# A change to a kernel

A Trainium2 kernel in raw Bass. Each change is traced through the code before it is run; then its result is given, and at the end why.

## The inputs

From the reference program:

~~~python
D_MODEL = 1024
BATCH = 1
SEQ = 512
DEPTH = 2
EXPAND = 2
D_INNER = EXPAND * D_MODEL
HEAD_DIM = 64
ROPE_THETA = 500000.0
ROPE_DIM = HEAD_DIM // 4
BLOCK = 128
EPS = 1e-6
DA_WIDTH = D_INNER // 2
DA_VDIM = 2 * HEAD_DIM
DA_HEADS = DA_WIDTH // DA_VDIM
HG_WIDTH = D_INNER - DA_WIDTH
HG_EXPAND = 128
HG_HEADS = HG_WIDTH // HG_EXPAND
HG_CHUNK = 64
SW_HEADS = D_INNER // HEAD_DIM
SW_KV_HEADS = SW_HEADS // 8
SW_WINDOW = 128
N_EVEN = (DEPTH + 1) // 2
N_ODD = DEPTH // 2
EVEN_SIZES = (DA_WIDTH, DA_WIDTH, DA_WIDTH, DA_WIDTH,
              HG_WIDTH, HG_WIDTH, HG_WIDTH, HG_WIDTH, HG_WIDTH)
ODD_SIZES = (D_INNER, SW_KV_HEADS * HEAD_DIM, SW_KV_HEADS * HEAD_DIM, D_INNER)
EVEN_IN = sum(EVEN_SIZES)
ODD_IN = sum(ODD_SIZES)
kernel_name = "hybrid_diffattn_hgrn2_swa_encoder"
_drawn_inputs = setup_inputs
def setup_inputs(seed: int = 0) -> dict:
    key = jax.random.key(seed)
    ks = jax.random.split(key, 16)
    f32 = jnp.float32
    nrm = lambda k, shp, sc: jax.random.normal(k, shp, f32) * sc
    return {
        "x": nrm(ks[0], (BATCH, SEQ, D_MODEL), 1.0),
        "norm_even": 1.0 + nrm(ks[1], (N_EVEN, D_MODEL), 0.02),
        "w_in_even": nrm(ks[2], (N_EVEN, D_MODEL, EVEN_IN), D_MODEL ** -0.5),
        "lambda_qk": nrm(ks[3], (N_EVEN, 4, HEAD_DIM), 0.1),
        "subln_w": 1.0 + nrm(ks[4], (N_EVEN, DA_VDIM), 0.02),
        "hgrn_norm_w": 1.0 + nrm(ks[5], (N_EVEN, HG_EXPAND), 0.02),
        "hgrn_lb_logits": nrm(ks[6], (2, N_EVEN, HG_WIDTH), 0.5),
        "w_out_even": nrm(ks[7], (N_EVEN, D_INNER, D_MODEL), D_INNER ** -0.5),
        "norm_odd": 1.0 + nrm(ks[8], (N_ODD, D_MODEL), 0.02),
        "w_in_odd": nrm(ks[9], (N_ODD, D_MODEL, ODD_IN), D_MODEL ** -0.5),
        "sink_logits": nrm(ks[10], (N_ODD, SW_HEADS), 0.5),
        "w_out_odd": nrm(ks[11], (N_ODD, D_INNER, D_MODEL), D_INNER ** -0.5),
        "final_norm": 1.0 + nrm(ks[12], (D_MODEL,), 0.02),
    }
def setup_inputs(seed=0):
    import zlib
    import numpy as np
    out = dict(_drawn_inputs(seed))
    spreads = {}
    factors = {'norm_even': 3.165,
     'lambda_qk': 8.0,
     'subln_w': 8.0,
     'hgrn_norm_w': 6.455,
     'norm_odd': 8.0,
     'sink_logits': 8.0,
     'final_norm': 2.893}
    for name, (base, spread) in spreads.items():
        noise = np.random.default_rng([zlib.crc32(name.encode()), seed]).standard_normal(out[name].shape)
        drawn = base * np.exp(spread * noise) if base else spread * noise
        out[name] = __import__('jax').numpy.asarray(drawn.astype(out[name].dtype))
    for name, factor in factors.items():
        out[name] = (out[name] * factor).astype(out[name].dtype)
    return out
~~~

## The kernel

This version passes the check below. Parts that the changes do not touch are left out, as marked.

~~~python
from contextlib import ExitStack
import numpy as np
import concourse.bass as bass
from concourse import mybir
ALU = mybir.AluOpType
ACT = mybir.ActivationFunctionType
AX_X = mybir.AxisListType.X
F32 = mybir.dt.float32
F32R = mybir.dt.float32r
BF16 = mybir.dt.bfloat16
U8 = mybir.dt.uint8
P = 128
SEQ = 512
DM = 1024
# ... lines 15 to 30 left out
EXP_LOG = "natural_log_exp_and_others"
# ... lines 32 to 34 left out
    def __init__(self, sem, per=0, lead=0, unit=1):
        self.sem, self.per, self.lead, self.unit = sem, per, lead, unit
    def at(self, h, n):
        return self.unit * (self.lead + self.per * h + n)
# ... lines 39 to 55 left out
        sem = lambda s: Count(ctx.enter_context(nc.semaphore(f"{name}_{s}")))
        self.squared, self.added, self.summed = map(sem, ("squared", "added", "summed"))
# ... lines 58 to 80 left out
class Unscaled:
    def __init__(self, nc, ctx, name, xT, w, hH, hL):
        sem = lambda s: Count(ctx.enter_context(nc.semaphore(f"{name}_{s}")))
        self.high, self.low = map(sem, ("high", "low"))
        self.xT, self.w, self.hH, self.hL = xT, w, hH, hL
    def split_high(self, act, k, of=None):
        of = self.xT[:, k] if of is None else of
        act.activation(self.hH[:, k], of, ACT.Copy, scale=self.w[:, k:k + 1]).then_inc(self.high.sem, 1)
    def split_low(self, dve, k, of=None):
        of = self.xT[:, k] if of is None else of
        dve.wait_ge(self.high.sem, self.high.at(0, k + 1))
        dve.scalar_tensor_tensor(out=self.hL[:, k], in0=of, scalar=self.w[:, k:k + 1],
                                 in1=self.hH[:, k].bitcast(F32), op0=ALU.mult,
                                 op1=ALU.subtract).then_inc(self.low.sem, 1)
class Handover:
    def __init__(self, nc, ctx, xT, wn, ones, eps, rstd):
# ... lines 97 to 106 left out
        self.third_high, self.third_low = (Count(ctx.enter_context(nc.semaphore(f"third_weights_{part}")))
                                           for part in ("high", "low"))
    def project(self, pe, w_hi, w_lo, bank, tiles):
        for k in tiles:
            pe.wait_ge(self.raw.low.sem, self.raw.low.at(0, k + 1))
# ... lines 112 to 114 left out
def even_layer(nc, w_raw, w_hi, w_lo, wn, rstd, xT, eye, ones, rope, eps, x, w_in, w_out, norm, lam, subln, hgw,
               rope_d, levels_d, eye_d, w_in_next, norm_next, over):
    with ExitStack() as ctx:
        sb = lambda name, shape, dt=F32: ctx.enter_context(nc.sbuf_tensor(name, shape, dt))
        sem = lambda name, *a, **k: Count(ctx.enter_context(nc.semaphore(name)), *a, **k)
# ... lines 120 to 161 left out
        S = [Bank(nc, ctx, "score0", 10, 0), Bank(nc, ctx, "score1", 10, 0)]
# ... lines 163 to 183 left out
        summed = sem("decays_summed", 2 * NC)
# ... lines 185 to 206 left out
        SECTION = {1: 5, 2: 6, 3: 7, 4: 4, 5: 8, 6: 3, 7: 0, 8: 1, 9: 2}
# ... lines 208 to 244 left out
        def _(sp):
            def load_x(a, i):
                part = x[2 * a * P:2 * (a + 1) * P, 2 * i * P:2 * (i + 1) * P].rearrange("(t p) d -> p t d", p=P)
                sp.dma_start(x_tiles[a][:, :, 2 * i * P:2 * (i + 1) * P], part).then_inc(x_landed[i].sem, DMA)
            def load_half(first, count):
                part, col = slice(first, first + 4), SECTION[7] * DM
                sp.dma_start(w_raw[0][:, part], w_cols[:, part, col:col + P]).then_inc(count.sem, DMA)
# ... lines 252 to 278 left out
            def move_q(h):
# ... lines 280 to 283 left out
                for c in range(2):
                    for part in range(2):
                        sp.dma_start(qs[HD * part:HD * part + HD, c, :].bitcast(F32),
                                     parts[HD * c:HD * c + HD, part, :].bitcast(F32)).then_inc(q_moved.sem, DMA)
# ... lines 288 to 313 left out
            def iteration(h, first, last):
# ... lines 315 to 317 left out
                if not last:
# ... lines 319 to 323 left out
                if not last:
# ... lines 325 to 341 left out
        def _(pe):
            pe.sem_inc(O.full.sem, 1)
            pe.sem_inc(W.full.sem, 1)
            def turn_x(k):
# ... lines 346 to 349 left out
                if k == 6:
                    pe.wait_ge(raw.low.sem, raw.low.at(0, 1))
# ... lines 352 to 363 left out
            def proj(h, n, first=0, end=KT):
                bank, use = bank_of(n)
                if n == -2 and first == 0:
                    pe.wait_ge(half_low.sem, half_low.at(0, 1))
                elif first == 0 or n == -2 and first <= 4 < end:
                    pe.wait_ge(w_low.sem, w_low.at(h, n))
                if first == 0:
                    if bank.free.due(h, use - 1):
                        pe.wait_ge(bank.free.sem, bank.free.at(h, use - 1))
                s = (n + 2) % 3
                for k in range(first, end):
                    if n == -2:
                        pe.wait_ge(raw.low.sem, raw.low.at(0, k + 1))
                    mm = split_product(pe, bank[:], w_hi[s][:, k], w_lo[s][:, k], hH[:, k], hL[:, k],
                                       k == 0, k == KT - 1)
                if end == KT:
                    mm.then_inc(bank.full.sem, 1)
# ... lines 381 to 519 left out
            def iteration(h, first, last):
# ... lines 521 to 546 left out
                if last:
# ... lines 548 to 618 left out
        def _(act):
            for i in range(2):
                part = x[2 * P:4 * P, 2 * i * P:2 * (i + 1) * P].rearrange("(t p) d -> p t d", p=P)
                act.dma_start(x_tiles[1][:, :, 2 * i * P:2 * (i + 1) * P], part).then_inc(x_landed[i].sem, DMA)
                if i == 0:
                    act.dma_start(eye[:], eye_d).then_inc(eye_landed.sem, DMA)
            act.preload_act_table_set(EXP_LOG)
            def keep_first_x():
                act.wait_ge(x_turned.sem, x_turned.at(0, 1))
                act.wait_ge(raw.low.sem, raw.low.at(0, 1))
                act.activation(xT[:, 0], XB[0][:], ACT.Copy).then_inc(x_kept[0].sem, 1)
            def keep_last_x(k):
                act.wait_ge(raw.low.sem, raw.low.at(0, KT))
# ... lines 632 to 635 left out
            def high(h, n):
                s = (n + 2) % 3
                act.wait_ge(w_in_sem[s].sem, w_in_sem[s].at(h, (n + 2) // 3))
                bank, use = bank_of(n - 3)
                if bank.full.due(h, use):
                    act.wait_ge(bank.full.sem, bank.full.at(h, use))
                act.activation(w_hi[s][:], w_raw[s][:], ACT.Copy).then_inc(w_high.sem, 1)
            def high_out(h, m):
# ... lines 644 to 646 left out
                elif O.full.due(h, 5):
# ... lines 648 to 711 left out
            def silu(h, n, into):
                bank, use = bank_of(n)
                act.wait_ge(bank.free.sem, bank.free.at(h, use))
                act.activation(into[:], into[:], ACT.Silu).then_inc(opened.sem, 1)
# ... lines 716 to 768 left out
            high(0, -1)
# ... lines 770 to 774 left out
            high(0, 0)
            rms.root(act, T)
            high(0, 1)
            act.wait_ge(lam_steps.sem, lam_steps.at(0, 2))
            act.activation(lam_e, lam_e, ACT.Exp).then_inc(lam_steps.sem, 1)
            high(0, 2)
# ... lines 781 to 784 left out
            def iteration(h, first, last, second=False):
                high(h, 3)
                soften(h, 0)
                high(h, 4)
# ... lines 789 to 798 left out
                high(h, 5)
# ... lines 800 to 805 left out
                high(h, 6)
# ... lines 807 to 809 left out
                high(h, 7)
# ... lines 811 to 817 left out
                if not first:
                    weigh_second(h, 3)
                    high(h, 8)
                silu(h, 4, query)
                silu(h, 5, gate_h)
# ... lines 823 to 827 left out
                if last:
# ... lines 829 to 831 left out
                silu(h, 6, gate_a)
                act.preload_act_table_set(EXP_LOG)
                if not first and not last:
                    keep_mix(h, 3)
                    keep_turned(h, 0)
                if not first and not last:
                    high_out(h, 0)
                if last:
                    end_of_last(h)
                    return
                if not first:
                    high(h, 9)
# ... lines 844 to 849 left out
                if first:
                    high(h, 8)
                root(h, 7, 2)
                if first:
                    high_out(h, 0)
                    high(h, 9)
# ... lines 856 to 859 left out
                high(h, 10)
                near_decays(h, 4)
                high(h, 11)
# ... lines 863 to 897 left out
        def _(dve):
# ... lines 899 to 948 left out
            def maxima(h, t):
                for c in range(2):
                    i = 2 * t + c
                    if t == 0 and S[c].free.due(h, -2):
                        dve.wait_ge(S[c].free.sem, S[c].free.at(h, -2))
                    dve.wait_ge(S[c].full.sem, S[c].full.at(h, t + 1))
                    dve.tensor_reduce(neg_max[:, i:i + 1], S[c][:], AX_X, ALU.max,
                                      negate=True).then_inc(neg_peak.sem, 1)
# ... lines 957 to 959 left out
            def weigh(h, t):
                b = weight[:, 2 * t + 1:2 * t + 2]
                dve.wait_ge(S[0].free.sem, S[0].free.at(h, t + 1))
                dve.wait_ge(S[1].free.sem, S[1].free.at(h, t + 1))
                if mixing.due(h, 4 * t):
                    dve.wait_ge(mixing.sem, mixing.at(h, 4 * t))
                dve.reciprocal(weight[:, 2 * t:2 * t + 2], row_sum[:, 2 * t:2 * t + 2]).then_inc(mixing.sem, 1)
                dve.wait_ge(mixing.sem, mixing.at(h, 4 * t + 1))
                dve.tensor_tensor(b, b, lam_t, ALU.mult).then_inc(mixing.sem, 1)
# ... lines 969 to 989 left out
            def gate_and_split(h, m):
# ... lines 991 to 999 left out
                elif final(h) and m == 0:
                    dve.wait_ge(PB[2].full.sem, PB[2].full.at(h, 2))
                elif O.full.due(h, -1 if m else 5):
# ... lines 1003 to 1006 left out
            def rotate(h, n):
                bank, use = bank_of(n)
                i = 0 if n == 7 else 5
                dve.wait_ge(bank.full.sem, bank.full.at(h, use))
                if roped.due(h, i):
                    dve.wait_ge(roped.sem, roped.at(h, i))
                dve.tensor_tensor(turned[:, 0], bank[:], rope[:, 0], ALU.mult).then_inc(roped.sem, 1)
                dve.stream_shuffle(turned[:, 1], bank[:], SWAP).then_inc(bank.free.sem, 1)
                dve.wait_ge(bank.free.sem, bank.free.at(h, use))
                dve.tensor_tensor(turned[:, 1], turned[:, 1], rope[:, 1], ALU.mult).then_inc(roped.sem, 1)
                dve.wait_ge(roped.sem, roped.at(h, i + 2))
                dve.tensor_tensor(turned[:, 0], turned[:, 0], turned[:, 1], ALU.add).then_inc(roped.sem, 1)
                dve.wait_ge(roped.sem, roped.at(h, i + 3))
                moved, count = (k_moved, 0) if n == 7 else (q_moved, 4)
                if moved.due(h, count):
                    dve.wait_ge(moved.sem, moved.at(h, count))
                if n == 7:
                    dve.tensor_scalar(parts[:, 0], turned[:, 0], SCALE, None, ALU.mult).then_inc(roped.sem, 1)
                    dve.wait_ge(roped.sem, roped.at(h, i + 4))
                    dve.scalar_tensor_tensor(out=parts[:, 1], in0=turned[:, 0], scalar=SCALE,
                                             in1=parts[:, 0].bitcast(F32), op0=ALU.mult,
                                             op1=ALU.subtract).then_inc(roped.sem, 1)
                else:
                    dve.tensor_copy(parts[:, 0], turned[:, 0]).then_inc(roped.sem, 1)
                    dve.wait_ge(roped.sem, roped.at(h, i + 4))
                    dve.tensor_tensor(parts[:, 1], turned[:, 0], parts[:, 0].bitcast(F32),
                                      ALU.subtract).then_inc(roped.sem, 1)
# ... lines 1034 to 1100 left out
            def low(h, n):
                s = (n + 2) % 3
                dve.wait_ge(w_high.sem, w_high.at(h, n))
                dve.tensor_tensor(w_lo[s][:], w_raw[s][:], w_hi[s][:].bitcast(F32),
                                  ALU.subtract).then_inc(w_low.sem, 1)
# ... lines 1106 to 1136 left out
            low(0, -1)
# ... lines 1138 to 1141 left out
            low(0, 0)
            first_lambda()
            scale_rope()
            rotate(-1, 7)
            low(0, 1)
            rotate(-1, 8)
            scale_vt(0, 0, 0)
            low(0, 2)
            last_lambda()
            scale(0, 1, keys[:, 0])
            def iteration(h, first, last, second=False):
                low(h, 3)
                gates(h, 0)
                scale(h, 2, keys[:, 1])
                low(h, 4)
                if second:
                    square_lows(h, 1)
                if first or second:
                    maxima(h, 0)
                gates(h, 1)
                if not first and not second:
                    maxima(h, 0)
                    square_lows(h, 1)
                weigh(h, 0)
                scale_vt(h, 3, 1 if first else 0)
                mixes(h, 0)
                if not first:
                    low(h, 5)
                maxima(h, 1)
                if first:
                    low(h, 5)
# ... lines 1173 to 1175 left out
                weigh(h, 1)
                both_keys(h)
                mixes(h, 1)
                low(h, 6)
                shift_keys(h)
                maxima(h, 2)
                far_differences(h)
                weigh(h, 2)
                maxima(h, 3)
                mixes(h, 2)
                if not first:
                    add_out(h, range(0, 2))
                    weigh(h, 3)
                scale(h, 4, query[:])
                scale(h, 5, gate_h[:])
                if first:
                    weigh(h, 3)
                if first:
                    low(h, 7)
# ... lines 1195 to 1197 left out
                if not first:
                    low(h, 7)
                    low(h, 8)
# ... lines 1201 to 1205 left out
                if last:
# ... lines 1207 to 1217 left out
                if not first:
                    low(h, 9)
# ... lines 1220 to 1226 left out
                if first:
                    low(h, 8)
                    low_out(h, 0)
                    low(h, 9)
# ... lines 1231 to 1237 left out
                if first:
# ... lines 1239 to 1241 left out
                    low(h, 10)
                    rotate(h, 7)
                    place_level(h, 3)
                    near_scale(h, 5)
                    low(h, 11)
# ... lines 1247 to 1249 left out
                    rotate(h, 8)
                else:
                    rotate(h, 7)
                    low(h, 10)
# ... lines 1254 to 1258 left out
                    low(h, 11)
                    rotate(h, 8)
# ... lines 1261 to 1314 left out
def odd_layer(nc, w_raw, w_hi, w_lo, rstd, xT, eye, rope, eps, w_in, w_out, norm_out, sink_d, band_d, out, over):
    with ExitStack() as ctx:
        sb = lambda name, shape, dt=F32: ctx.enter_context(nc.sbuf_tensor(name, shape, dt))
        sem = lambda name, *a, **k: Count(ctx.enter_context(nc.semaphore(name)), *a, **k)
# ... lines 1319 to 1331 left out
        summed = sb("summed", [P, SEQ])
# ... lines 1333 to 1349 left out
        S = [Bank(nc, ctx, f"odd_score{a}", 8) for a in range(2)]
# ... lines 1351 to 1367 left out
        swap, added = sem("halves_swapped", 8), sem("halves_added", 4)
        opened = sem("gate_opened", 2)
        spread_out = sem("weights_spread", 2)
        scaled_y, y_high, y_low = sem("odd_y_scaled", 2), sem("odd_y_high", 2), sem("odd_y_low", 2)
# ... lines 1372 to 1409 left out
        def turn_of(half, steady):
            return 3 * half + 1 if steady else 6
        block = ctx.enter_context(nc.Block())
        @block.sync
        def _(sp):
# ... lines 1415 to 1458 left out
            def iteration(h, zeroth, last):
                for n in (4,) if zeroth else (3, 4):
                    if last:
# ... lines 1462 to 1468 left out
                if not last:
# ... lines 1470 to 1492 left out
        def _(pe):
            def proj(h, n, first=0, end=KT):
                bank, use = bank_of(h, n)
                if first == 0:
                    if n == -3:
                        pe.wait_ge(over.third_low.sem, over.third_low.at(0, 1))
                    else:
                        pe.wait_ge(w_low.sem, w_low.at(h, n))
                    if bank.free.due(h, use - 1):
                        pe.wait_ge(bank.free.sem, bank.free.at(h, use - 1))
                s = slot(n)
                for k in range(first, end):
                    mm = split_product(pe, bank[:], w_hi[s][:, k], w_lo[s][:, k], hH[:, k], hL[:, k],
                                       k == 0, k == KT - 1)
                if end == KT:
                    mm.then_inc(bank.full.sem, through(h, n))
            def scores(h, half, t):
# ... lines 1510 to 1512 left out
                for a in range(2):
# ... lines 1514 to 1516 left out
                    for part in range(2):
                        keys = ks[:, bass.ds((2 * key_head(h, half) + part) * SEQ + lo * P, n * P)]
                        mm = pe.matmul(at, query, keys, start=part == 0, stop=part == 1)
# ... lines 1520 to 1530 left out
            def values(h, half, t, group):
# ... lines 1532 to 1537 left out
                for j in range(n):
                    value = v[:, lo + j, 2 * half + group].rearrange("p i f -> p (i f)")
                    for part in range(2):
                        mm = pe.matmul(at, value, probsT[:, part, j].rearrange("p a q -> p (a q)"),
                                       start=j == 0 and part == 0, stop=j == n - 1 and part == 1)
                if t % 2 == 1:
                    mm.then_inc(O.full.sem, 1)
            def turn_weight(h_before, before, use):
                if W.free.due(h_before + before, use - 1):
                    pe.wait_ge(W.free.sem, W.free.at(h_before + before, use - 1))
                pe.wait_ge(spread_out.sem, spread_out.at(h_before, before + 1))
                for t in range(NC):
                    mm = pe.transpose(W[:, t * P:(t + 1) * P], spread[:, 2 * t:2 * t + 2].rearrange("p a f -> p (a f)"),
                                      eye[:])
                mm.then_inc(W.full.sem, 1)
            def out_tile(h, j):
                bank, use = tile_bank(j)
                pe.wait_ge(y_low.sem, y_low.at(h, 0))
                pe.wait_ge(o_low.sem, o_low.at(h, 0))
                pe.wait_ge(bank.free.sem, bank.free.at(h, use - 1))
                for m in range(2):
                    mm = split_product(pe, bank[:], o_hi[:, m, j * P:(j + 1) * P], o_lo[:, m, j * P:(j + 1) * P],
                                       y[:, m, 0], y[:, m, 1], m == 0, m == 1)
                mm.then_inc(bank.full.sem, 1)
            def turn_values(g):
                pe.wait_ge(PB[1].free.sem, PB[1].free.at(0, g - 2))
                if v_kept.due(0, g):
                    pe.wait_ge(v_kept.sem, v_kept.at(0, g))
                for c in range(NC):
                    mm = pe.transpose(T[0][:, c * P:(c + 1) * P], vt[:, c * P:(c + 1) * P], eye[:])
                mm.then_inc(v_turned.sem, 1)
            def first_head():
                proj(0, -3)
                turn_values(0)
                proj(0, -2)
                proj(0, -1)
                turn_values(1)
                proj(0, 0, 0, 3)
                pe.wait_ge(k_moved.sem, k_moved.at(0, 4))
                scores(0, 0, 0)
                proj(0, 0, 3)
                pe.wait_ge(v_kept.sem, v_kept.at(0, 2))
                turns(0, 0, 0)
                scores(0, 0, 1)
                proj(0, 1, 0, 4)
                values(0, 0, 0, 0)
                turns(0, 0, 1)
                scores(0, 0, 2)
                proj(0, 1, 4)
# ... lines 1587 to 1595 stand in the diff
                proj(0, 2, 7)
                proj(0, 3, 0, 2)
                values(0, 0, 3, 0)
                turns(0, 1, 0)
                scores(0, 1, 1)
                turn_weight(0, 0, turn_of(1, False))
                proj(0, 3, 2)
                values(0, 1, 0, 0)
                turns(0, 1, 1)
                scores(0, 1, 2)
                proj(0, 4, 0, 4)
                values(0, 1, 1, 0)
                turns(0, 1, 2)
                scores(0, 1, 3)
                proj(0, 4, 4)
                values(0, 1, 2, 0)
            def half_step(h, half, group, group_before, last):
                n = 1 if half == 0 else 3
                before, h_before = 1 - half, (h if half else h - 1)
                turns(h_before, before, 3)
                scores(h, half, 0)
                proj(h, n, 0, 4)
                values(h_before, before, 3, group if half else group_before)
                proj(h, n, 4, 8)
                turns(h, half, 0)
                scores(h, half, 1)
                turn_weight(h_before, before, turn_of(half, True))
                proj(h, n + 1, 0, 4)
                values(h, half, 0, group)
                proj(h, n + 1, 4, 8)
                turns(h, half, 1)
                scores(h, half, 2)
                out_tile(h, 4 * half)
                values(h, half, 1, group)
                out_tile(h, 4 * half + 1)
                turns(h, half, 2)
                scores(h, half, 3)
                out_tile(h, 4 * half + 2)
                values(h, half, 2, group)
                out_tile(h, 4 * half + 3)
            def iteration(h, group, group_before, last=False):
                half_step(h, 0, group, group_before, last)
                if not last:
                    half_step(h, 1, group, group_before, last)
            def late_tile(j, bank, use):
                h = HEADS - 1
# ... lines 1642 to 1671 left out
            def last_values(t):
# ... lines 1673 to 1678 left out
                for j in range(n):
                    value = v[:, lo + j, 3].rearrange("p i f -> p (i f)")
                    for part in range(2):
                        mm = pe.matmul(at, value, probsT[:, part, j].rearrange("p a q -> p (a q)"),
                                       start=j == 0 and part == 0, stop=j == n - 1 and part == 1)
# ... lines 1684 to 1706 left out
            iteration(HEADS - 1, 1, 1, last=True)
# ... lines 1708 to 1754 left out
        def _(act):
            def high(h, n):
                s = slot(n)
                act.wait_ge(w_in_sem[s].sem, w_in_sem[s].at(h, (n + 2) // SLOTS))
                if n != 1:
                    bank, use = bank_of(h, n - (SLOTS if n > 1 else 3))
                    act.wait_ge(bank.full.sem, bank.full.at(h, use))
                act.activation(w_hi[s][:], w_raw[s][:], ACT.Copy).then_inc(w_high.sem, 1)
# ... lines 1763 to 1773 left out
                                   accum_out=row_sum[:, i:i + 1]).then_inc(softened[a].sem, 1)
            def high_turn(h, half, t):
                _, n = window(t)
                for a in range(2):
                    act.wait_ge(T[a].full.sem, T[a].full.at(h, tile_use(half, t)))
                    act.activation(probsT[:, 0, 0:n, a], chunked(T[a][:, 0:n * P]),
                                   ACT.Copy).then_inc(probs_high[a].sem, 1)
            def spread_weight(h, half):
                act.wait_ge(weighed.sem, weighed.at(h, 2 * half + 2))
                act.activation(spread[:], weight[:, 8 * half:8 * half + 8].unsqueeze(2).broadcast_to([P, 2 * NC, HD]),
                               ACT.Copy).then_inc(spread_out.sem, 1)
            def swap_halves(h, half, i):
                act.wait_ge(O.full.sem, O.full.at(h, 2 * half + i + 1))
                by_head = O[:].rearrange("p (t a q) -> p t a q", t=2, a=2)
                act.activation(swapped[0:HD, 0:2], by_head[HD:P, :, 0], ACT.Copy).then_inc(swap.sem, 1)
                act.activation(swapped[HD:P, 0:2], by_head[0:HD, :, 1], ACT.Copy).then_inc(swap.sem, 1)
            def high_y(h, half):
                act.wait_ge(scaled_y.sem, scaled_y.at(h, half + 1))
                act.wait_ge(W.full.sem, W.full.at(h, 6))
                act.activation(y[:, half, 0], gated[:, half], ACT.Copy).then_inc(y_high.sem, 1)
            def exp_sink(h, half):
                act.wait_ge(sink_shift.sem, sink_shift.at(h, half + 1))
                at = weight[:, 8 * half:8 * half + 8]
                act.activation(at, at, ACT.Exp).then_inc(sink_exp.sem, 1)
            def silu(h, n, half):
                bank, use = bank_of(h, n)
                act.wait_ge(bank.free.sem, bank.free.at(h, use))
                act.activation(gate[:, half], gate[:, half], ACT.Silu).then_inc(opened.sem, 1)
            def keep_values(g):
                act.wait_ge(v_turned.sem, v_turned.at(0, g + 1))
                act.activation(v[:, :, 2 * g:2 * g + 2, 0], T[0][:].rearrange("p (c e f) -> p c e f", e=2, f=HD),
                               ACT.Copy).then_inc(v_high.sem, 1)
            high(0, -2)
            high(0, -1)
            high(0, 0)
            keep_values(0)
            high(0, 1)
            keep_values(1)
            def half_step(h, half, zeroth, last):
                before, h_before = 1 - half, (h if half else h - 1)
                first, outs = zeroth and not half, not zeroth and not half
                if not first:
                    high_turn(h_before, before, 3)
                if outs:
                    high_y(h - 1, 0)
                    high_out(h - 1, 0)
# ... lines 1820 to 1839 stand in the diff
                else:
                    high(h, 6)
                if outs:
# ... lines 1843 to 1848 stand in the diff
                exp_sink(h, half)
            def iteration(h, zeroth, last):
                half_step(h, 0, zeroth, last)
                if not last:
                    half_step(h, 1, zeroth, last)
            def high_first_y():
                act.wait_ge(scaled_y.sem, scaled_y.at(HEADS - 1, 1))
                act.wait_ge(q_moved.sem, q_moved.at(HEADS - 1, 4))
                act.activation(parts[:, 0], gated[:, 0], ACT.Copy).then_inc(y_high.sem, 1)
            def swap_last():
                act.wait_ge(PB[1].full.sem, PB[1].full.at(HEADS - 1, 2))
                act.wait_ge(O.free.sem, O.free.at(HEADS - 1, 3))
                by_head = PB[1][:].rearrange("p (t a q) -> p t a q", t=2, a=2)
                act.activation(swapped[0:HD, 0:2], by_head[HD:P, :, 0], ACT.Copy).then_inc(swap.sem, 1)
                act.activation(swapped[HD:P, 0:2], by_head[0:HD, :, 1], ACT.Copy).then_inc(swap.sem, 1)
            def exp_pair_sink(p):
                act.wait_ge(pair_shift.sem, pair_shift.at(0, p + 1))
                at = weight[:, 8 + 4 * p:12 + 4 * p]
                act.activation(at, at, ACT.Exp).then_inc(pair_exp.sem, 1)
            def spread_pair(p):
                act.wait_ge(pair_weighed.sem, pair_weighed.at(0, 2 * p + 2))
                act.wait_ge(W.full.sem, W.full.at(HEADS - 1, 5))
                of = weight[:, 8 + 4 * p:12 + 4 * p].unsqueeze(2).broadcast_to([P, NC, HD])
                act.activation(spread[:, 4 * p:4 * p + 4], of, ACT.Copy).then_inc(pair_spread.sem, 1)
            def high_pair(p):
                act.wait_ge(W.free.sem, W.free.at(HEADS - 1, 7 + p))
                act.wait_ge(W.full.sem, W.full.at(HEADS - 1, 6))
                act.activation(y[:, 1, 0, pair(p)], gated[:, 1, pair(p)], ACT.Copy).then_inc(pair_high.sem, 1)
            def square_rows(p, ats):
                for n, (t, i) in ats:
                    act.wait_ge(row_turned[p].sem, row_turned[p].at(0, n))
                    act.activation(ks[:, (2 * t + i) * SEQ:(2 * t + i + 1) * SEQ], ROWS[t, i][0][:], ACT.Square,
                                   accum_out=row_squares[:, t, i:i + 1]).then_inc(row_squared[p].sem, 1)
            def root_rows(p):
                at = row_rstd[:, 2 * p:2 * p + 2]
                act.wait_ge(row_rooted[p].sem, row_rooted[p].at(0, 1))
                act.activation(at, at, ACT.Ln, bias=eps, scale=1.0 / DM).then_inc(row_rooted[p].sem, 1)
                act.wait_ge(row_rooted[p].sem, row_rooted[p].at(0, 2))
                act.activation(at, at, ACT.Exp, scale=-0.5).then_inc(row_rooted[p].sem, 1)
            def scale_weighted(t, i, n):
                at = rows[t][:, i * SEQ:(i + 1) * SEQ]
                act.wait_ge(row_rooted[t // 2].sem, row_rooted[t // 2].at(0, 3))
                act.wait_ge(row_weighted.sem, row_weighted.at(0, n))
                act.activation(at, at, ACT.Copy, scale=row_rstd[:, t:t + 1]).then_inc(kept_scalar.sem, 1)
            iteration(0, True, False)
            with act.Fori(1, HEADS - 1) as h:
                iteration(h, False, False)
            iteration(HEADS - 1, False, True)
            silu(HEADS - 1, 2, 1)
            act.preload_act_table_set(EXP_LOG)
# ... lines 1899 to 1929 left out
        def _(dve):
# ... lines 1931 to 1940 left out
            def scale_gate(h, n, half, weight_use=None):
                bank, use = bank_of(h, n)
                dve.wait_ge(bank.full.sem, bank.full.at(h, use))
                if weight_use is not None:
                    dve.wait_ge(W.free.sem, W.free.at(h, weight_use))
                dve.tensor_tensor(gate[:, half], bank[:], rstd[:], ALU.mult).then_inc(bank.free.sem, through(h, n))
            ROTATED = {-5: -15, -3: -10, -1: -5, 0: 0, 1: 0, 3: 5}
            def rotate(h, n):
                bank, use = bank_of(h, n)
                i = ROTATED[n]
                dve.wait_ge(bank.full.sem, bank.full.at(h, use))
                if roped.due(h, i):
                    dve.wait_ge(roped.sem, roped.at(h, i))
                dve.tensor_tensor(turned[:, 0], bank[:], rope[:, 0], ALU.mult).then_inc(roped.sem, 1)
                dve.stream_shuffle(turned[:, 1], bank[:], SWAP).then_inc(bank.free.sem, through(h, n))
                dve.wait_ge(bank.free.sem, bank.free.at(h, use))
                dve.tensor_tensor(turned[:, 1], turned[:, 1], rope[:, 1], ALU.mult).then_inc(roped.sem, 1)
                dve.wait_ge(roped.sem, roped.at(h, i + 2))
                dve.tensor_tensor(turned[:, 0], turned[:, 0], turned[:, 1], ALU.add).then_inc(roped.sem, 1)
            def part(h, n):
                i = ROTATED[n]
                dve.wait_ge(roped.sem, roped.at(h, i + 3))
                if n in (-3, 0):
                    dve.wait_ge(k_moved.sem, k_moved.at(0, 4 if n else 8))
                elif n == -1:
                    dve.wait_ge(q_moved.sem, q_moved.at(0, 0))
                elif n > 0:
                    dve.wait_ge(q_moved.sem, q_moved.at(h, 4 * (n // 2)))
                dve.tensor_copy(parts[:, 0], turned[:, 0]).then_inc(roped.sem, 1)
                dve.wait_ge(roped.sem, roped.at(h, i + 4))
                dve.tensor_tensor(parts[:, 1], turned[:, 0], parts[:, 0].bitcast(F32),
                                  ALU.subtract).then_inc(roped.sem, 1)
# ... lines 1973 to 1976 left out
            def maxima(h, half, t):
                lo, n = window(t)
                i, at = 8 * half + 2 * t, (lo - t + 1) * P
                if t == 0:
                    take_sinks(h, half)
                    dve.wait_ge(lowered.sem, lowered.at(h, half + 1))
                for a in range(2):
                    dve.wait_ge(S[a].full.sem, S[a].full.at(h, tile_use(half, t)))
                    if T[a].full.due(h, tile_use(half, t) - 2):
                        dve.wait_ge(T[a].full.sem, T[a].full.at(h, tile_use(half, t) - 2))
                    dve.sem_inc(mask_go.sem, 1)
                    dve.tensor_tensor_reduce(out=probs[:, t % 2, a, 0:n * P], in0=S[a][:, 0:n * P],
                                             in1=band[:, at:at + n * P], scale=-SCALE, scalar=lowest[:, half, a:a + 1],
                                             op0=ALU.add, op1=ALU.min,
                                             accum_out=neg_max[:, i + a:i + a + 1]).then_inc(S[a].free.sem, 1)
            def low_turn(h, half, t):
                _, n = window(t)
                for a in range(2):
                    dve.wait_ge(probs_high[a].sem, probs_high[a].at(h, tile_use(half, t)))
                    dve.tensor_tensor(probsT[:, 1, 0:n, a], chunked(T[a][:, 0:n * P]),
                                      probsT[:, 0, 0:n, a].bitcast(F32), ALU.subtract).then_inc(T[a].free.sem, 1)
# ... lines 1998 to 2001 left out
            def shift_sink(h, half):
                for a in range(2):
                    dve.wait_ge(S[a].free.sem, S[a].free.at(h, tile_use(half, NC - 1)))
                sinks = sink[:, bass.ds(2 * KT * half + 2 * h, 2)].unsqueeze(1).broadcast_to([P, NC, 2])
                by_tile = lambda ap: ap[:, 8 * half:8 * half + 8].rearrange("p (t a) -> p t a", a=2)
                dve.tensor_tensor(by_tile(weight), by_tile(neg_max), sinks, ALU.add).then_inc(sink_shift.sem, 1)
            def weigh(h, half):
                at = slice(8 * half, 8 * half + 8)
                dve.wait_ge(sink_exp.sem, sink_exp.at(h, half + 1))
                for a in range(2):
                    dve.wait_ge(softened[a].sem, softened[a].at(h, tile_use(half, NC - 1)))
                dve.tensor_tensor(weight[:, at], weight[:, at], row_sum[:, at], ALU.add).then_inc(weighed.sem, 1)
                dve.wait_ge(weighed.sem, weighed.at(h, 2 * half + 1))
                dve.reciprocal(weight[:, at], weight[:, at]).then_inc(weighed.sem, 1)
            def add_halves(h, half, i):
                dve.wait_ge(swap.sem, swap.at(h, 4 * half + 2 * i + 2))
                by_head = O[:].rearrange("p (t a q) -> p t a q", t=2, a=2)
                to = chunked(summed[:])[:, 2 * i:2 * i + 2]
                dve.tensor_tensor(to[0:HD], by_head[0:HD, :, 0], swapped[0:HD, 0:2],
                                  ALU.add).then_inc(added.sem, 1)
                dve.tensor_tensor(to[HD:P], by_head[HD:P, :, 1], swapped[HD:P, 0:2],
                                  ALU.add).then_inc(O.free.sem, 1)
            def apply_weight(h, before, use):
                dve.wait_ge(W.full.sem, W.full.at(h, use))
                dve.tensor_tensor(gated[:, before], W[:], gate[:, before], ALU.mult).then_inc(W.free.sem, 1)
            def scale_y(h_before, before, h, use):
                dve.wait_ge(W.free.sem, W.free.at(h, use))
                dve.wait_ge(added.sem, added.at(h_before, 2 * before + 2))
                dve.wait_ge(O.free.sem, O.free.at(h_before, 2 * before + 2))
                dve.tensor_tensor(gated[:, before], gated[:, before], summed[:], ALU.mult).then_inc(scaled_y.sem, 1)
# ... lines 2032 to 2035 left out
            def add_out(h, j):
                bank, use = tile_bank(j)
                dve.wait_ge(bank.full.sem, bank.full.at(h, use))
                dve.wait_ge(bank.free.sem, bank.free.at(h, use - 1))
                dve.tensor_tensor(xT[:, j], xT[:, j], bank[:], ALU.add).then_inc(bank.free.sem, 1)
            def low(h, n):
                s = slot(n)
                dve.wait_ge(w_high.sem, w_high.at(h, n))
                dve.tensor_tensor(w_lo[s][:], w_raw[s][:], w_hi[s][:].bitcast(F32),
                                  ALU.subtract).then_inc(w_low.sem, 1)
            def low_out(h, m):
                dve.wait_ge(o_high.sem, o_high.at(h, m + 1))
                dve.tensor_tensor(o_lo[:, m], o_raw[:, m], o_hi[:, m].bitcast(F32),
                                  ALU.subtract).then_inc(o_low.sem, 1)
            dve.wait_ge(over.rms.rooted.sem, over.rms.rooted.at(0, 1))
            take_values(0)
            scale_rope()
            low(0, -2)
            rotate(0, -5)
            part(0, -5)
            low(0, -1)
            dve.wait_ge(landed.sem, landed.at(0, 2))
            dve.tensor_scalar(neg_sink[:], sink[:], -1.0, None, ALU.mult).then_inc(ready.sem, 1)
            dve.wait_ge(ready.sem, ready.at(0, 1))
            rotate(0, -3)
            keep_values(0)
            part(0, -3)
            take_values(1)
            low(0, 0)
            low(0, 1)
            def half_step(h, half, zeroth, last):
                before, h_before = 1 - half, (h if half else h - 1)
                first, use = zeroth and not half, turn_of(half, not zeroth)
                out = lambda j: zeroth or add_out(h, 4 * half + j)
                if not first:
                    low_turn(h_before, before, 3)
                maxima(h, half, 0)
                if first:
                    keep_values(1)
                    rotate(0, -1)
                if not first:
                    weigh(h_before, before)
                if half:
                    low(h, 4)
                elif not first:
# ... lines 2081 to 2088 stand in the diff
                    low(h, 5)
                low_turn(h, half, 0)
                maxima(h, half, 1)
                if first:
                    part(0, -1)
                    rotate(0, 0)
                else:
                    apply_weight(h, before, use)
                    scale_y(h_before, before, h, use)
                if not zeroth:
                    rotate(h, 2 * half + 1)
                    part(h, 2 * half + 1)
                if not half and not first:
                    low_y(h - 1, 1)
                low_turn(h, half, 1)
                maxima(h, half, 2)
# ... lines 2105 to 2114 stand in the diff
                if last:
                    low(h, 3)
                if not zeroth:
                    scale_gate(h, 2 * half + 2, 1 - half, use)
                add_halves(h, half, 0)
                out(1)
                if not zeroth:
                    low_turn(h, half, 2)
                    maxima(h, half, 3)
                out(2)
                shift_sink(h, half)
                if last:
                    low(h, 4)
                elif not half:
                    low(h, 3)
                else:
# ... lines 2131 to 2142 stand in the diff
                dve.tensor_tensor(xT[:, j], xT[:, j], bank[:], ALU.add).then_inc(bank.free.sem, 1)
            def low_first_y():
                dve.wait_ge(y_high.sem, y_high.at(HEADS - 1, 1))
                dve.tensor_tensor(parts[:, 1], gated[:, 0], parts[:, 0].bitcast(F32),
                                  ALU.subtract).then_inc(y_low.sem, 1)
            def add_last_halves():
                dve.wait_ge(swap.sem, swap.at(HEADS - 1, 8))
                by_head = PB[1][:].rearrange("p (t a q) -> p t a q", t=2, a=2)
                to = chunked(summed[:])[:, 2:4]
                dve.tensor_tensor(to[0:HD], by_head[0:HD, :, 0], swapped[0:HD, 0:2],
                                  ALU.add).then_inc(added.sem, 1)
                dve.tensor_tensor(to[HD:P], by_head[HD:P, :, 1], swapped[HD:P, 0:2],
                                  ALU.add).then_inc(PB[1].free.sem, 1)
            def shift_pair_sink(p):
                for a in range(2):
                    dve.wait_ge(S[a].free.sem, S[a].free.at(HEADS - 1, tile_use(1, 2 * p + 1)))
                sinks = sink[:, 2 * KT + 2 * (HEADS - 1):2 * KT + 2 * HEADS].unsqueeze(1).broadcast_to([P, 2, 2])
                by_tile = lambda ap: ap[:, 8 + 4 * p:12 + 4 * p].rearrange("p (t a) -> p t a", a=2)
                dve.tensor_tensor(by_tile(weight), by_tile(neg_max), sinks, ALU.add).then_inc(pair_shift.sem, 1)
            def weigh_pair(p):
                at = slice(8 + 4 * p, 12 + 4 * p)
                dve.wait_ge(pair_exp.sem, pair_exp.at(0, p + 1))
                for a in range(2):
                    dve.wait_ge(softened[a].sem, softened[a].at(HEADS - 1, tile_use(1, 2 * p + 1)))
                dve.tensor_tensor(weight[:, at], weight[:, at], row_sum[:, at], ALU.add).then_inc(pair_weighed.sem, 1)
                dve.wait_ge(pair_weighed.sem, pair_weighed.at(0, 2 * p + 1))
                dve.reciprocal(weight[:, at], weight[:, at]).then_inc(pair_weighed.sem, 1)
            def gate_pair(p):
                dve.wait_ge(PB[1].free.sem, PB[1].free.at(HEADS - 1, 1))
                dve.wait_ge(added.sem, added.at(HEADS - 1, 2 + p + 1))
                if p:
                    dve.wait_ge(PB[1].free.sem, PB[1].free.at(HEADS - 1, 2))
                else:
                    dve.wait_ge(O.free.sem, O.free.at(HEADS - 1, 3))
                dve.tensor_tensor(gated[:, 1, pair(p)], gate[:, 1, pair(p)], summed[:, pair(p)],
                                  ALU.mult).then_inc(pair_gated.sem, 1)
            def weight_pair(p):
                dve.wait_ge(W.full.sem, W.full.at(HEADS - 1, 7 + p))
                dve.wait_ge(pair_gated.sem, pair_gated.at(0, p + 1))
                dve.tensor_tensor(gated[:, 1, pair(p)], gated[:, 1, pair(p)], W[:, pair(p)],
                                  ALU.mult).then_inc(W.free.sem, 1)
            def low_pair(p):
                dve.wait_ge(pair_high.sem, pair_high.at(0, p + 1))
                dve.tensor_tensor(y[:, 1, 1, pair(p)], gated[:, 1, pair(p)], y[:, 1, 0, pair(p)].bitcast(F32),
                                  ALU.subtract).then_inc(pair_low.sem, 1)
            def add_two(p, j):
# ... lines 2189 to 2216 left out
            maxima(HEADS - 1, 1, 0)
            weigh(HEADS - 1, 0)
            low_turn(HEADS - 1, 0, 3)
            add_late(4, W, 4)
            add_late(5, PB[0], 4)
            add_halves(HEADS - 1, 0, 1)
            low_turn(HEADS - 1, 1, 0)
            maxima(HEADS - 1, 1, 1)
            shift_pair_sink(0)
            apply_weight(HEADS - 1, 0, 5)
            scale_y(HEADS - 1, 0, HEADS - 1, 5)
            low_first_y()
            low_turn(HEADS - 1, 1, 1)
            maxima(HEADS - 1, 1, 2)
# ... lines 2231 to 2233 left out
            maxima(HEADS - 1, 1, 3)
            shift_pair_sink(1)
            low_turn(HEADS - 1, 1, 2)
            add_halves(HEADS - 1, 1, 0)
            gate_pair(0)
            low_turn(HEADS - 1, 1, 3)
# ... lines 2240 to 2268 left out
def hybrid_encoder(nc, x, norm_even, w_in_even, lambda_qk, subln_w, hgrn_norm_w, w_out_even, norm_odd, w_in_odd,
                   sink_logits, w_out_odd, final_norm, rope_d, levels_d, eye_d, band_d, out):
    with ExitStack() as ctx:
# ... lines 2272 to 2277 left out
        w_hi, w_lo = ([sb(f"w_{part}{i}", [P, KT, P], F32R) for i in range(3)] for part in ("hi", "lo"))
# ... lines 2279 to 2326 left out
~~~

## The check

Each version is built for the chip and then run in the instruction-level simulator with its race detector on. The run must end, and the outputs must be finite and agree with the reference within bounds. A version can fail by a data race, a semaphore race, a deadlock, NaN or inf, wrong values, a read of memory that it has not written, or a refusal by the build. The simulator fills memory that was never written with NaN and refuses most reads of bytes that still belong to an earlier tile. The race detector takes semaphore waits and drains, with what follows from them, as order. Queue order serves between TensorE's matmuls and transposes, except in the row-tile case below; on another engine it does not order a compute instruction's write after an earlier compute instruction's read, whatever the distance. It also counts as data races, when nothing orders them, two engines on one PSUM bank and 32-partition quadrant, reads included; two matmuls from different row tiles of one tiling mode into one bank and quadrant; and two Pool instructions in which different Q7 cores both read or both write the same 16 partitions, the cores being counted from each operand's start partition. A wait on an engine's compute instruction covers its earlier compute instructions. Most reads of SBUF or PSUM bytes last written under another tensor's name are refused, padding included.

## Change 1, to the kernel above

~~~diff
--- before.py
+++ after.py
@@ -1587,9 +1587,9 @@
                 values(0, 0, 1, 0)
                 turns(0, 0, 2)
                 scores(0, 0, 3)
-                proj(0, 2, 0, 5)
+                proj(0, 2, 0, 6)
                 values(0, 0, 2, 0)
-                proj(0, 2, 5, 7)
+                proj(0, 2, 6, 7)
                 turns(0, 0, 3)
                 pe.wait_ge(k_moved.sem, k_moved.at(0, 8))
                 scores(0, 1, 0)
@@ -1820,20 +1820,27 @@
                     high_out(h - 1, 1)
                 if half:
                     high(h, 4)
+                if half and not zeroth:
                     high(h, 5)
                 soft_max(h, half, 0)
+                if half and zeroth:
+                    high(h, 5)
                 if not first:
                     spread_weight(h_before, before)
                     swap_halves(h_before, before, 1)
-                    if zeroth:
-                        silu(0, 1, 0)
+                if not zeroth:
                     silu(h_before, 4 - 2 * half, half)
                 high_turn(h, half, 0)
                 if first:
                     high(0, 2)
-                act.preload_act_table_set(EXP_LOG)
+                if not zeroth:
+                    act.preload_act_table_set(EXP_LOG)
                 soft_max(h, half, 1)
-                if not half:
+                if half and zeroth:
+                    silu(0, 1, 0)
+                    silu(0, 2, 1)
+                    act.preload_act_table_set(EXP_LOG)
+                elif not half:
                     high(h, 3)
                     if last:
                         high(h, 4)
@@ -1843,6 +1850,8 @@
                     high_y(h - 1, 1)
                 high_turn(h, half, 1)
                 soft_max(h, half, 2)
+                if half and zeroth:
+                    high(h, 6)
                 swap_halves(h, half, 0)
                 high_turn(h, half, 2)
                 soft_max(h, half, 3)
@@ -2081,8 +2090,6 @@
                     low_out(h - 1, 0)
                     low_out(h - 1, 1)
                     low_y(h - 1, 0)
-                if zeroth and half:
-                    scale_gate(0, 2, 1)
                 if not first:
                     add_halves(h_before, before, 1)
                 if half:
@@ -2105,10 +2112,6 @@
                 if first:
                     low(0, 2)
                     part(0, 0)
-                elif zeroth:
-                    rotate(0, 3)
-                    part(0, 3)
-                if zeroth:
                     low_turn(h, half, 2)
                     maxima(h, half, 3)
                 out(0)
@@ -2131,12 +2134,36 @@
                     low(h, 6)
                 if first:
                     scale_gate(0, 1, 0)
-                elif zeroth:
-                    scale_gate(h, 4, 0, use)
                 out(3)
+            def second_step():
+                use = turn_of(1, False)
+                low_turn(0, 0, 3)
+                maxima(0, 1, 0)
+                weigh(0, 0)
+                low(0, 4)
+                scale_gate(0, 2, 1)
+                add_halves(0, 0, 1)
+                low_turn(0, 1, 0)
+                maxima(0, 1, 1)
+                low(0, 5)
+                rotate(0, 3)
+                part(0, 3)
+                low_turn(0, 1, 1)
+                maxima(0, 1, 2)
+                apply_weight(0, 0, use)
+                scale_y(0, 0, 0, use)
+                dve.wait_ge(scaled_y.sem, scaled_y.at(0, 1))
+                add_halves(0, 1, 0)
+                low_turn(0, 1, 2)
+                maxima(0, 1, 3)
+                shift_sink(0, 1)
+                low(0, 6)
+                scale_gate(0, 4, 0, use)
             def iteration(h, zeroth, last):
                 half_step(h, 0, zeroth, last)
-                if not last:
+                if zeroth:
+                    second_step()
+                elif not last:
                     half_step(h, 1, zeroth, last)
             def add_late(j, bank, use):
                 dve.wait_ge(bank.full.sem, bank.full.at(HEADS - 1, use))
~~~

### Trace

1. Hunks in the diff's order.
- PE `first_head`: the split of `proj(0, 2, ...)` around `values(0, 0, 2, 0)` moves from 5 to 6. Buffers: bank of n=2 and O.
- ACT `half_step`, zeroth step: `high(0, 5)` goes after `soft_max(0, 1, 0)`. `silu(0, 1, 0)` and `silu(0, 2, 1)` go after `soft_max(0, 1, 1)`. The preload follows them, and half 0 loses its preload. Semaphores: `w_high`, `opened`, `bank.free`.
- ACT: `high(0, 6)` goes after `soft_max(0, 1, 2)`.
- DVE `half_step`: the zeroth second-half branches are removed (`scale_gate(0, 2, 1)`, `rotate(0, 3)`, `part(0, 3)`, `scale_gate(h, 4, 0, use)`), and the zeroth tile 2/3 pair goes under `if first`.
- DVE `second_step`: a new function for h=0, half 1, with `dve.wait_ge(scaled_y.sem, scaled_y.at(0, 1))`. Buffers: gate, gated, summed, turned, parts, w_lo, probs, probsT.

2. PE. The pieces for n=2 are now `proj(0, 2, 0, 6)`, `proj(0, 2, 6, 7)` and `proj(0, 2, 7)`, so k runs 0..5, 6, 7. `start` is at k=0 and the increment comes only with `end == KT`. The bank wait stays under `first == 0`. Could `values` clear its bits? `values` writes O through its own address `at`, with different start groups before and after as well. The coverage of k is complete and the order unchanged.

3. ACT control flow. Zeroth half 0: `first` is true, so spread and swap are skipped, `not zeroth` skips silu, `high_turn(0,0,0)`, `high(0,2)`, `soft_max(0,0,1)`, then `elif not half` gives `high(0,3)`. Zeroth half 1: `high(0,4)`, `soft_max(0,1,0)`, `high(0,5)`, `spread_weight(0,0)`, `swap_halves(0,0,1)`, `high_turn(0,1,0)`, `soft_max(0,1,1)`, two silus, preload, `high_turn(0,1,1)`, `soft_max(0,1,2)`, `high(0,6)`, `swap_halves(0,1,0)`. Middle h: `if half and not zeroth` keeps 4 and 5 together, silu runs unconditionally as before, and `else: high(h, 6)` is reached in half 1. The last h takes only half 0. `w_high` order 4, 5, 6 holds, and so does `opened` order.

4. Is the EXP set missing without half 0's preload? `soft_max(0,0,0)` already ran its exponential before the removed preload. The Skill's activation page says that the back end puts a load before every activation that needs one. The new preload follows both silus, so the exponential set is active on leaving. Closed.

5. Gate for head 0: who orders `silu(0, 1, 0)` before `apply_weight(0, 0, 6)`? `apply_weight` waits only `W.full`, and W's turn depends on `spread_out`, which ACT raises before the silu. That wait does not cover the silu. Before the change, `low_turn(0,1,0)` covered it, because `high_turn(0,1,0)` came after the silu. That cover is gone now. In `second_step`, however, `apply_weight` comes after `low_turn(0, 1, 1)`, which waits `probs_high[a]` from `high_turn(0,1,1)`, and ACT issues that after both silus. A wait on an engine's compute instruction covers its earlier compute instructions, so the read of `gate[:, 0]` is ordered.

6. The silus' own inputs. `silu(0,1,0)` waits the free count raised by `scale_gate(0,1,0)` at the end of half 0. `silu(0,2,1)` waits `scale_gate(0,2,1)`, which DVE issues before `add_halves(0,0,1)`. Can `rotate(0,3)` meet the first wait instead? DVE raises its counts in order, and the earlier gate's increment meets a `>=` wait first. The rest of `bank_of` is left out, but the order of frees for n=1, 2, 3, 4 is the same as before.

7. Reuse of summed. `scale_y(0,0,0,6)` reads all of `summed`, and `add_halves(0,1,0)` then overwrites columns 0:2. The old code had `rotate(0,3)` between them with waits on DVE's own increments, which covered the read. The rotate is now earlier. The new wait takes its place: `scale_y` is the first raiser of `scaled_y`, so at(0,1) counts exactly it. The read in `scale_y` of what `add_halves(0,0,*)` wrote is held by `added.at(0,2)` and `O.free.at(0,2)`. Both closed.

8. `swapped`: `swap_halves(0,1,0)` waits `O.full.at(0,3)`, raised by `values(0,1,1)`. The lines in `values` that wait on O are left out, but their partners `O.free` and `swap` keep count and order (frees from halves 0/0, 0/1, 1/0). `add_halves(0,1,0)` waits `swap.at(0,6)`, reached by that same swap.

9. `rotate(0,3)`: i=5, and it waits `roped.at(0,5)`, all five steps of n=0 on `turned`. Then come 7, 8 and, in `part`, 8 and 9, with `q_moved.at(0,4)` protecting `parts`. The move into `qs` happens on a queue whose waits are left out. The steady step issues `rotate(h,3)` and `part(h,3)` at the same place, after `maxima(h,1,1)` and before `low_turn(h,1,1)`, with the same counts.

10. `scale_gate(0, 4, 0, 6)` overwrites `gate[:, 0]`, which `apply_weight` read on the same engine. It waits `W.free` at use 6, raised by `apply_weight`, and the silu's write is covered by step 5. Closed. `gate[:, 1]` is written only by n=2 and its silu.

11. Weight slots. `high(0,5)` waits `proj(0,1)`'s full and `high(0,6)` waits that of n=2 (SLOTS is left out; n=1 having no wait points to 4). `low(0,5)` and `low(0,6)` wait `w_high` of the same n. PE's `proj(0,3)` and `proj(0,4)` need `low(0,3)` (half 0) and `low(0,4)` (before the gate), neither moved. No overwrite is exposed.

12. Deadlock walk through the second half. DVE reaches `scale_gate(0,2,1)` once PE has done `scores(0,1,0)` and `proj(0,2,7)`. PE continues through `values(0,0,3)` (after `low_turn(0,0,3)`), `turns(0,1,0)` (after `soft_max(0,1,0)`) and `scores(0,1,1)`. `turn_weight` needs `spread_weight`, which needs `weigh(0,0)`, issued before. `add_halves(0,0,1)` needs the swap after `values(0,0,3)`. `low(0,5)` needs `high(0,5)`, already issued before spread. `rotate(0,3)` needs `proj(0,3,2)`, which follows `turn_weight` and does not wait `apply_weight`.

13. Next, `low_turn(0,1,1)` needs `high_turn(0,1,1)`, after `soft_max(0,1,1)`, the silus and `turns(0,1,1)`. PE gets there after `values(0,1,0)`, which needs `low_turn(0,1,0)` and the add of step 12. `maxima(0,1,2)` lets `soft_max(0,1,2)` run. `high(0,6)` asks only for a landed weight and n=2. Then `values(0,1,1)`, swap, `add_halves(0,1,0)`, `high_turn(0,1,2)`, `low_turn(0,1,2)` and `maxima(0,1,3)` follow in a line. `values(0,1,2)` wants the O free just raised. `shift_sink` precedes ACT's `exp_sink(0,1)`. No cycle.

14. Ordering that ACT may have drawn from the moved silus: `high_turn(0,1,0)` overwrites `probsT[:, 0]`, but it waits `T.full` of `turns(0,1,0)`, issued on PE after `values(0,0,3)`, the last reader. DVE's `low_turn(0,0,3)` read precedes that `values`. Closed without the silu. PSUM: DVE's reads of PB banks, T and O keep the same free/full pairs, and W is read by `apply_weight` after `W.full`.

15. DVE half 0 at zeroth: `low(0,2)`, `part(0,0)`, `low_turn(0,0,2)`, `maxima(0,0,3)`, `add_halves(0,0,0)`, as before. `second_step` holds every call of the old second half once; `out(j)` was a no-op there. Names resolve in the enclosing function, and no new operand form appears.

16. Weighing: the riskiest new access is `apply_weight`'s read of `gate[:, 0]` after the later silu, closed by `low_turn(0, 1, 1)`. The next is the overwrite of `summed`, closed by the added `scaled_y` wait. No fault emerged. The remaining uncertainty is the left-out waits of the moves and loads. The forecast is a pass.

Verdict before the run: it passes the check (chance of passing: 88 in 100).

### Result

The version passed the check. It also gave the right result on a Trainium2 chip.

## Why change 1 passed

A near version failed with a data race:

~~~text
RaceCondition: Single-core race (core 0)
WRITE(summed) without proper synchronization with prior op READ(summed) which is DVE instruction #1197, but this WRITE is only synchronized with DVE instructions through #1196.
Prior Instruction I-7384 : DVE TensorTensor wait:S[odd_out_free]>=2 out=[dt.float32@gated_set:[[1024, 128], [1, 512]]] in=[dt.float32@gated_set:[[1024, 128], [1, 512]], dt.float32@summed_set:[[512, 128], [1, 512]]] op=AluOpType.mult  update:S[odd_y_scaled]++1
[cut]
~~~

From that version to this one:

~~~diff
--- before.py
+++ after.py
@@ -2153,4 +2153,5 @@
                 apply_weight(0, 0, use)
                 scale_y(0, 0, 0, use)
+                dve.wait_ge(scaled_y.sem, scaled_y.at(0, 1))
                 add_halves(0, 1, 0)
                 low_turn(0, 1, 2)
~~~

The easiest place to break was `summed`. `scale_y(0, 0, 0, use)` reads all of it, and `add_halves(0, 1, 0)` then writes chunks 0:2 of `chunked(summed[:])`, in both partition halves, on the same engine. The check says that, off TensorE, queue order does not order a compute instruction's write after an earlier compute instruction's read. In the old order `rotate(0, 3)` and `part(0, 3)` stood between the two, and their waits on `bank.free` and `roped`, which DVE itself raises after `scale_y`, covered the read. The change moves them ahead of `scale_y`.

The added line `dve.wait_ge(scaled_y.sem, scaled_y.at(0, 1))` takes their place: `scale_y` raises `scaled_y` with its multiply, and at(0, 1) is its first count.

The near version lacks only that line. Its message names a WRITE of `summed` against a READ by DVE instruction #1197, a multiply that updates `odd_y_scaled`, with the write synchronized only through #1196. `scale_y`'s own earlier wait on `W.free`, raised by `apply_weight`, reaches just short of that multiply. The deciding rule comes from the check's statement, and the message confirms it.

The moved silu is closed too: `apply_weight` follows `low_turn(0, 1, 1)`, whose `probs_high` wait covers ACT's earlier silus.

The trace in hindsight. The forecast was right, and step 7 decided it: it named the lost cover of `rotate(0, 3)` and the wait that replaces it. Step 5 closed the other real risk, the gate read.

Step 2 is incomplete rather than wrong: its question about cleared bits rests on the bank of `values` differing from that of n=2, and both `at` and `bank_of` are left out.

Steps 8, 9, 11 and 14 lean on left-out lines: the waits in `values`, `turns` and the moves, and `SLOTS`. The pass settles those doubts for the simulator, and the chip run gave the right result.

Two details are loose: the columns 0:2 of step 7 are chunks 0:2 of `chunked(summed[:])`, and step 9 puts a `roped` wait at 8 in `rotate`, which waits at 5 and 7 only; the wait at 8 stands in `part`.

To carry over. When a reordering moves instructions away from between a read and a later overwrite on the same Vector queue, check whether their waits were what ordered the pair, and whether a wait on the reader's own semaphore now stands there.
